# A change to a kernel

A Trainium2 kernel in Tile. Each change is traced through the code before it is run; then its result is given, and at the end why.

## The inputs

From the reference program:

~~~python
D_MODEL = 1024
BATCH = 1
SEQ = 1024
DEPTH = 1
CHUNK = 128
GM_GROUPS = 8
GM_WIDTH = 512
GM_GROUP_DIM = GM_WIDTH // GM_GROUPS
N_HEADS = 8
N_KV_HEADS = 2
HEAD_DIM = 64
Q_PER_KV = N_HEADS // N_KV_HEADS
Q_WIDTH = N_HEADS * HEAD_DIM
KV_WIDTH = N_KV_HEADS * HEAD_DIM
WINDOW = 128
BLOCK = 128
N_BRANCH = 2
D_FF = ((-(-8 * D_MODEL // 3) + 255) // 256) * 256
IN_WIDTH = 2 * GM_WIDTH + Q_WIDTH + 2 * KV_WIDTH + N_BRANCH * D_MODEL
N_MOD = 6
EPS = 1e-6
NEG_INF = -1e30
kernel_name = "hybrid_gmlp_swa_alibi_adaln_encoder"
_drawn_inputs = setup_inputs
def setup_inputs(seed: int = 0) -> dict:
    key = jax.random.key(seed)
    ks = jax.random.split(key, 20)
    f32 = jnp.float32
    def nrm(k, shape, scale):
        return jax.random.normal(k, shape, f32) * scale
    def gain(k, shape):
        return 1.0 + 0.02 * jax.random.normal(k, shape, f32)
    L, D = DEPTH, D_MODEL
    return {
        "x": nrm(ks[0], (BATCH, SEQ, D), 1.0),
        "c": nrm(ks[1], (BATCH, D), 1.0),
        "w_ada": nrm(ks[2], (L, D, N_MOD * D), 0.5 * D ** -0.5),
        "b_ada": nrm(ks[3], (L, N_MOD * D), 0.02),
        "norm1_g": gain(ks[4], (L, D)),
        "w_in": nrm(ks[5], (L, D, IN_WIDTH), D ** -0.5),
        "gm_v_g": gain(ks[6], (L, GM_WIDTH)),
        "gm_w_s": nrm(ks[7], (L, GM_GROUPS, CHUNK, CHUNK), CHUNK ** -0.5),
        "gm_b_s": gain(ks[8], (L, GM_GROUPS, CHUNK)),
        "q_norm_g": gain(ks[9], (L, HEAD_DIM)),
        "k_norm_g": gain(ks[10], (L, HEAD_DIM)),
        "attn_sink": nrm(ks[11], (L, N_HEADS), 0.5),
        "w_a": nrm(ks[12], (L, GM_WIDTH, D), GM_WIDTH ** -0.5),
        "w_b": nrm(ks[13], (L, Q_WIDTH, D), Q_WIDTH ** -0.5),
        "w_o": nrm(ks[14], (L, D, D), D ** -0.5),
        "norm2_g": gain(ks[15], (L, D)),
        "w_ffn_in": nrm(ks[16], (L, D, 2 * D_FF), D ** -0.5),
        "w_ffn_out": nrm(ks[17], (L, D_FF, D), D_FF ** -0.5),
    }
def setup_inputs(seed=0):
    import zlib
    import numpy as np
    out = dict(_drawn_inputs(seed))
    spreads = {}
    factors = {'b_ada': 2.792,
     'norm1_g': 8.0,
     'gm_v_g': 8.0,
     'gm_b_s': 8.0,
     'q_norm_g': 8.0,
     'k_norm_g': 8.0,
     'attn_sink': 8.0,
     'norm2_g': 8.0}
    for name, (base, spread) in spreads.items():
        noise = np.random.default_rng([zlib.crc32(name.encode()), seed]).standard_normal(out[name].shape)
        drawn = base * np.exp(spread * noise) if base else spread * noise
        out[name] = __import__('jax').numpy.asarray(drawn.astype(out[name].dtype))
    for name, factor in factors.items():
        out[name] = (out[name] * factor).astype(out[name].dtype)
    return out
~~~

## The kernel

This version passes the check below. Parts that the changes do not touch are left out, as marked.

~~~python
from contextlib import ExitStack
import concourse.bass as bass
import concourse.tile as tile
from concourse import mybir
from concourse.masks import make_identity
from concourse._compat import with_exitstack
F32 = mybir.dt.float32
F32R = mybir.dt.float32r
BF16 = mybir.dt.bfloat16
AF = mybir.ActivationFunctionType
ALU = mybir.AluOpType
AX = mybir.AxisListType
PSUM = bass.MemoryType.PSUM
P = 128
D = 1024
S = 1024
KT = D // P
HALF = 512
NT = HALF // P
NB = S // P
GW = 512
GROUPS = 8
HD = 64
NH = 8
NKV = 2
QPK = NH // NKV
DFF = 2816
NF = DFF // P
EPS = 1e-6
NEG = -1e30
UNIT = 1024
FA, FB, FC = 2, 1, 4
# ... lines 33 to 39 stand in the diff
    WAIT = {"V": 0.08, "A": 0.08, "T": 0.4, "G": 0.1, "load": 3.5, "pair": 4.8, "row": 4.6, "none": 0.0, "store": 4.0}
    def __init__(self):
        self.ops, self.last, self.users = [], {}, {}
    def add(self, eng, cost, fn, reads=(), writes=()):
        n = len(self.ops)
        deps = set()
        for r in reads:
            if r in self.last:
                deps.add(self.last[r])
        for w in writes:
            deps.update(self.users.get(w, ()))
            if w in self.last:
                deps.add(self.last[w])
        for r in reads:
            self.users.setdefault(r, []).append(n)
        for w in writes:
            self.last[w], self.users[w] = n, []
        self.ops.append((eng, self.COST[cost], fn, deps, self.WAIT.get(cost, self.WAIT.get(eng))))
    def order(self, free):
        n = len(self.ops)
        late = [1e9] * n
        t = 0.0
        for i, (eng, cost, *_) in enumerate(self.ops):
            if eng == "T":
                late[i] = t
                t += cost
        for i in reversed(range(n)):
            for j in self.ops[i][3]:
                late[j] = min(late[j], late[i] - self.ops[j][1] - self.ops[j][4])
        queues = {e: [i for i in range(n) if self.ops[i][0] == e] for e in "VATDG"}
        now = {e: free.get(e, 0.0) for e in queues}
        done, start = {}, {}
        while len(start) < n:
            best = None
            for e, q in queues.items():
                for i in q[:1] if e in "TD" else q:
# ... lines 76 to 92 left out
def kernel_body(
    ctx: ExitStack,
    tc: tile.TileContext,
    xA: bass.AP,
    xB: bass.AP,
    xT: bass.AP,
# ... lines 99 to 115 left out
):
# ... lines 117 to 129 left out
    V, A, G, T = (Engine(e) for e in (nc.vector, nc.scalar, nc.gpsimd, nc.tensor))
# ... lines 131 to 138 left out
    psum = ctx.enter_context(pool("psum", 4, space=PSUM))
# ... lines 140 to 144 left out
        return psum.tile([P, 512], F32, tag="mm", name=nm("mm"))
    def at_bank():
        return psum.tile([P, 512], F32, tag="at", name=nm("at"))
# ... lines 148 to 164 left out
    def load(dst, src):
        ins = nc.sync.dma_start(dst, src)
        if not manual[0]:
            tc.keep_in_program_order(ins)
# ... lines 169 to 179 left out
    def raw_unit(src, halves=False):
        r = wpool.tile([P, UNIT], F32, tag="raw", name=nm("raw"))
        if halves:
            load(r.rearrange("p (h c) -> p h c", h=2),
                 src.rearrange("(h a) (b c) -> (a b) h c", h=2, b=2))
        else:
            load(r, src)
# ... lines 187 to 192 left out
        (eng or V).tensor_tensor(l, r, h.bitcast(F32), op=ALU.subtract)
        return h, l
    def mm3(out, a, b, first, last):
        T.matmul(out, a[0], b[0], start=first, stop=False)
        T.matmul(out, a[0], b[1], start=False, stop=False)
        T.matmul(out, a[1], b[0], start=False, stop=last)
    ident = const.tile([P, P], F32, tag="ident", name="ident")
    make_identity(nc, ident)
    ones = const.tile([P, P], F32, tag="ones", name="ones")
    V.memset(ones, 1.0)
    zeros = const.tile([P, P], F32R, tag="zeros", name="zeros")
    V.tensor_scalar(zeros, ones, 0.0, None, op0=ALU.mult)
# ... lines 205 to 208 left out
    epsc = const.tile([P, 1], F32, tag="epsc", name="epsc")
    V.memset(epsc, EPS)
# ... lines 211 to 214 left out
    def load_cond():
        load(cc[:, :80], cols)
    def silu_rows():
        pcs = [at_bank() for _ in range(2)]
        for i in range(KT):
            T.transpose(pcs[i // 4][:, (i % 4) * P : (i % 4 + 1) * P],
# ... lines 221 to 233 left out
    def ada_dot(r, col, cast=None, then=None, dot=None):
        c1 = slice(col, col + 1)
        if dot is None:
            dot = acc_mod[:, c1]
            V.scalar_tensor_tensor(out=r, in0=r, scalar=1.0, in1=silu_c, op0=ALU.mult, op1=ALU.mult,
                                   accum_out=dot)
# ... lines 240 to 249 left out
        A.activation(mod[:, c1], dot, AF.Identity, bias=added[:, c1], scale=factor)
    def ada_pair(k):
        r = midt(F32, 2)
        if k > 3:
            load(r.rearrange("p a b -> p (a b)"), w_ada1[k])
        else:
            for i in range(2):
                load(r[:, i, :], blocks(w_ada1[k])[i])
        return r
    x1d = dram.tile([D, S], F32, tag="x1d", name="x1d")
    hd = dram.tile([2, D, HALF], F32, tag="hd", name="hd")
    cd = dram.tile([P, D], F32, tag="cd", name="cd")
    pd = dram.tile([2, KT, 2, P, HALF], F32, tag="pd", name="pd")
    md = dram.tile([2, PLAIN_GATES * P, HALF], F32, tag="md", name="md")
    NP = NF // 2
    wS = dram.tile([NP, P, 4 * HALF], F32, tag="wS", name="wS")
    tA = dram.tile([NP, P, 4 * HALF], F32, tag="tA", name="tA")
    tB = dram.tile([NP, P, 4 * HALF], F32, tag="tB", name="tB")
    sO = dram.tile([KT // 2, P, 4 * HALF], F32, tag="sO", name="sO")
    sF = dram.tile([READY, P, 4 * HALF], F32, tag="sF", name="sF")
    apool_ctx = ExitStack()
    apool = apool_ctx.enter_context(pool("apool"))
    attp = apool_ctx.enter_context(pool("attp", 6))
    silu_c = apool.tile([P, D], F32, tag="silu_c", name="silu_c")
    rows = apool.tile([P, GW + 2 * HD + NH], F32, tag="rows", name="rows")
    vgain, gq, gk = rows[:, :GW], rows[:, GW : GW + HD], rows[:, GW + HD : GW + 2 * HD]
    sinkb = rows[:, GW + 2 * HD :]
    gqk = apool.tile([P, HD], F32, tag="gqk", name="gqk")
    nsink = apool.tile([P, NH], F32, tag="nsink", name="nsink")
    bias = apool.tile([P, NH, 384], BF16, tag="bias", name="bias")
    def attention_constants():
        load(rows, rowv.partition_broadcast(P))
        tc.keep_in_program_order(V.scalar_tensor_tensor(
            out=gqk, in0=gq, scalar=HD ** -0.5, in1=gk, op0=ALU.mult, op1=ALU.mult))
        V.tensor_scalar(nsink, sinkb, -1.0, None, op0=ALU.mult)
    def bias_base():
        d0, d1 = tmp()[:, :384], tmp()[:, :384]
        G.iota(d0, pattern=[[1, 384]], base=-P, channel_multiplier=-1,
# ... lines 288 to 301 stand in the diff
    def keep_going(bank, one, zero, n):
        for _ in range(n):
            T.matmul(bank, zero, one.unsqueeze(1).to_broadcast([P, 4, P]), start=False, stop=False)
    def rstd(sums, n, r):
        ms = sm(5, "ms")
        V.tensor_scalar(ms[:, :n], sums, 1.0 / D, EPS, op0=ALU.mult, op1=ALU.add)
        G.tensor_tensor(r[:, :n], ms[:, :n], nhalf[:, :n], op=ALU.pow)
    def col_rstd(ss, n, r):
        pt = at_bank()
        for i in range(n):
            T.matmul(pt[:, i : i + 1], ss[:, i * P : (i + 1) * P], ones[:, 0:1], start=True, stop=True)
        rstd(pt[:, :n], n, r)
    def spread(r, n):
        bc = at_bank()
        for i in range(n):
            T.transpose(bc[:, i * P : (i + 1) * P], r[:, i : i + 1].to_broadcast([P, P]), ident)
        return bc[:, : n * P]
    def ss_tile():
        return small.tile([P, 640], F32, tag="ss", name=nm("ss"), bufs=1)
    rcol = [const.tile([P, 5], F32, tag=f"rcol{i}", name=f"rcol{i}") for i in range(4)]
    def sumsq(src, first, ss):
        if first:
            A.activation(ss, src, AF.Square)
        else:
            q = tmp()
            A.activation(q, src, AF.Square)
            V.tensor_tensor(ss, ss, q, op=ALU.add)
    def modulate(src, rb, k, sc, sh, hH, hL, dst):
        shift = mod[:, sh + k : sh + k + 1]
        V.scalar_tensor_tensor(out=dst, in0=src, scalar=mod[:, sc + k : sc + k + 1], in1=rb,
                               op0=ALU.mult, op1=ALU.mult)
        A.activation(hH, dst, AF.Identity, bias=shift)
        V.scalar_tensor_tensor(out=hL, in0=dst, scalar=shift, in1=hH.bitcast(F32),
                               op0=ALU.add, op1=ALU.subtract)
    def split(src, dh, dl, eng=None):
        A.copy(dh, src)
        (eng or V).tensor_tensor(dl, src, dh.bitcast(F32), op=ALU.subtract)
    def kv_norms(banks, n):
        ms = sm(10, "kms")
        i = 0
        for bk, w in banks:
            m = w // 256
            kk = tmp()[:, : 2 * P].rearrange("p (t c) -> p t c", c=P)
            A.activation(kk[:, :m, :], bk[:, :w].rearrange("p (t c) -> p t c", c=256)[:, :, :P],
                         AF.Square)
# ... lines 347 to 367 left out
    def k_transpose(i, kds):
        n = len(kds)
        pt = at_bank()
        for h in range(NKV):
            for a, kd in enumerate(kds):
                o = (h * n + a) * P
                T.transpose(pt[:, o : o + P], kd[:, h].rearrange("p a b -> p (a b)"), ident)
# ... lines 375 to 378 left out
    def q_norm(q):
        qq = tmp()
        A.activation(qq, q, AF.Square)
        ms = sm(NH, "qms")
        V.tensor_reduce(out=ms, in_=qq.rearrange("p (h d) -> p h d", d=HD), axis=AX.X, op=ALU.add)
        V.tensor_scalar(ms, ms, 1.0 / HD, EPS, op0=ALU.mult, op1=ALU.add)
        r = sm(NH, "qrs")
        G.tensor_tensor(r, ms, nhalf[:, :NH], op=ALU.pow)
        return r
    def q_mult(q, r):
        q3 = q.rearrange("p (h d) -> p h d", d=HD)
        V.tensor_tensor(q3, q3, r.unsqueeze(2).to_broadcast([P, NH, HD]), op=ALU.mult)
# ... lines 391 to 400 left out
    def q_transpose(qhls, qdst):
        for g, qhl in enumerate(qhls):
            pt = at_bank()
            for j in range(4):
                T.transpose(pt[:, j * P : (j + 1) * P].bitcast(F32R),
# ... lines 406 to 412 left out
    def scores(b, koff, kv, qs):
# ... lines 414 to 418 left out
        for j in range(QPK):
            h = kv * QPK + j
            ps = at_bank()
            T.matmul(ps[:, :n], qs[:, h, :], kbuf[:, 0, kv, kc], start=True, stop=False)
            T.matmul(ps[:, :n], qs[:, h, :], kbuf[:, 1, kv, kc], start=False, stop=True)
            lb = attp.tile([P, 384], F32, tag="lb", name=nm("lb"), bufs=8)[:, :n]
            V.tensor_tensor_reduce(
                out=lb, in0=ps[:, :n], in1=bias[:, h, c0 : c0 + n], op0=ALU.add,
                op1=ALU.min, scale=-1.0, scalar=nsink[:, h : h + 1], accum_out=nmx[:, j : j + 1],
# ... lines 428 to 430 left out
    def exps(lbs, nmx, es, kv):
        V.tensor_tensor(es, sinkb[:, kv * QPK : (kv + 1) * QPK], nmx, op=ALU.add)
        den = sm(QPK, "den")
        for j in range(QPK):
            act[0] = after(A.activation(lbs[j], lbs[j], AF.Exp, bias=nmx[:, j : j + 1], scale=-1.0,
                                        accum_out=den[:, j : j + 1]), act[0])
        act[0] = after(A.activation(es, es, AF.Exp), act[0])
        return den
    def normalise(lbs, es, den):
        V.tensor_tensor(den, den, es, op=ALU.add)
        V.reciprocal(den, den)
        for j in range(QPK):
            V.tensor_scalar(lbs[j], lbs[j], den[:, j : j + 1], None, op0=ALU.mult)
    def transposed(lbs):
        pts = []
        for c in range(0, lbs[0].shape[-1], P):
            pt = at_bank()
            for j in range(QPK):
                T.transpose(pt[:, j * P : (j + 1) * P], lbs[j][:, c : c + P], ident)
# ... lines 450 to 454 left out
    def values(b, koff, kv, pts, vts, i, oH, oL):
        lo = window(b, koff)[0]
        po = at_bank()
        for sb, pt in enumerate(pts):
            vt = vts[lo + sb]
            for e in range(2):
                T.matmul(po, vt[:, kv, :], pt[e], start=sb + e == 0,
# ... lines 462 to 477 left out
    def merged_sums(p):
        t = mid.tile([P, 2048], F32, tag="mid", name=nm("wo"))
        for i in range(2):
            load(t[:, i * UNIT : (i + 1) * UNIT], w_o[2 * p + i])
        a11, a12, a21, a22 = (t[:, i * HALF : (i + 1) * HALF] for i in range(4))
# ... lines 483 to 498 left out
    def ada_late(r, col, row):
        V.scalar_tensor_tensor(out=r, in0=r, scalar=1.0, in1=row, op0=ALU.mult, op1=ALU.mult,
                               accum_out=acc_mod[:, col : col + 1])
        if col % 4 == 3:
            b = slice(col - 3, col + 1)
            if col < SH2:
                V.scalar_tensor_tensor(out=mod[:, b], in0=acc_mod[:, b], scalar=0.5, in1=base[:, b],
                                       op0=ALU.mult, op1=ALU.add)
            elif SC2 <= col < GT2:
                V.tensor_tensor(mod[:, b], acc_mod[:, b], g2c[:, col - SC2 - 3 : col - SC2 + 1], op=ALU.mult)
                V.tensor_tensor(mod[:, b], mod[:, b], base[:, b], op=ALU.add)
            else:
                V.tensor_tensor(mod[:, b], acc_mod[:, b], bada[:, b], op=ALU.add)
    def ada_next(n, row=None):
        for i in range(n):
            col = ada_queue.pop(0)
            if row is None or i:
                r = raw_unit(w_ada2[col - GT1])
            else:
                r = fps[0].tile([P, UNIT], F32, tag="ru", name=nm("ru"))
                load(r, w_ada2[col - GT1])
            ada_late(r, col, silu_c if row is None else row)
    def ada_load():
        r = midt(F32, 2)
        for i in range(2):
            col = ada_queue.pop(0)
            load(r[:, i, :], w_ada2[col - GT1])
            ada_loaded.append((r[:, i, :], col))
    def halo_mod(xh, k):
        A.activation(xh[:, k, :], xh[:, k, :], AF.Identity, scale=mod[:, SC1 + k : SC1 + k + 1],
                     bias=mod[:, SH1 + k : SH1 + k + 1])
    def x_rows(hf, k):
        return xB[k * P : (k + 1) * P, :] if hf else xA[:, k * HALF : (k + 1) * HALF]
    def half(hf):
        base = hf * NT
        koff = 0 if hf == 0 else NT - 1
        if hf == 0:
            in_order[0] = True
# ... lines 537 to 543 stand in the diff
                     xA[:, k * HALF : (k + n) * HALF])
                if k == 2:
                    load_cond()
            hd_store = lambda q, f: f(
                hd[0, q * HALF : (q + 1) * HALF, :].rearrange("(a p) t -> p a t", p=P), xt2[q])
            r = ada_pair(0)
            wq0, wk0 = (wpool.tile([P, UNIT], F32, tag="raw", name=nm("raw")) for _ in range(2))
            r1 = midt(F32, 2)
            load(r1[:, 0, :], blocks(w_ada1[1])[0])
            wq_half, wk_half = (blocks(w[0]) for w in (w_q, w_kv))
            load(wq0[:, :512], wq_half[0])
            load(wk0[:, :512], wk_half[0])
            load(r1[:, 1, :], blocks(w_ada1[1])[1])
# ... lines 557 to 563 stand in the diff
            sqs = [midt(F32, 4) for _ in range(2)]
            sq = [sqs[k // 4][:, k % 4, :] for k in range(KT)]
            add = lambda i, j: V.tensor_tensor(sq[i], sq[i], sq[j], op=ALU.add)
            square = lambda k: A.activation(sq[k], xt[k], AF.Square)
            def square_dve(k):
                V.tensor_tensor(sq[k], xt[k], xt[k], op=ALU.mult)
            def column_sums(q, last=False):
                for i in range(NT):
                    T.matmul(total[:, i * P : (i + 1) * P], q[:, i * P : (i + 1) * P], ones,
                             start=False, stop=last and i == NT - 1)
            square(0)
            square(1)
            add(0, 1)
            square(2)
            A.activation(silu_col, ccol, AF.Silu)
            cond = silu_rows()
            column_sums(sq[0])
            square(3)
            ada_base(V)
            add(2, 3)
            column_sums(sq[2])
            square_dve(5)
            square(4)
            add(4, 5)
            column_sums(sq[4])
            square(6)
            square_dve(7)
            silu_cond(cond)
            add(6, 7)
            column_sums(sq[6], True)
            root = sm(5, "ms")
            A.activation(root[:, :NT], total.rearrange("p (a b) -> p a b", b=P)[:, :, 0], AF.Sqrt, scale=1.0 / D, bias=epsc)
            wq, wk = ([wpool.tile([P, UNIT], F32R, tag=x, name=nm(x)) for x in ("wh", "wl")]
                      for _ in range(2))
            ada_dot(r[:, 0, :], SC1)
            V.reciprocal(rcol[0][:, :NT], root[:, :NT])
# ... lines 600 to 605 left out
            for i in range(NT):
                T.transpose(rp[:, i * P : (i + 1) * P], rcol[0][:, i : i + 1].to_broadcast([P, P]), ident)
            tot4 = at_bank()
            dot1 = tot4[:, 2 * P : 3 * P]
            for i in range(KT):
                T.matmul(dot1, r1[:, 0, i * P : (i + 1) * P], silu_col[:, i : i + 1].to_broadcast([P, P]),
# ... lines 612 to 616 left out
            in_order[0] = True
        nkv = NT + 1 - 2 * hf
        qps = [mm_bank() for _ in range(NT)]
        late = []
        if hf == 1:
            kbk = [at_bank() for _ in range(3)]
            kps = [kbk[t][:, :256] for t in range(nkv)]
        for k in range(KT):
            if hf == 0:
                x = xt[k]
                sh = mod[:, SH1 + k : SH1 + k + 1]
                if k < KT - 1:
                    r = ada_pair(k + 1) if k else r1
                V.scalar_tensor_tensor(
                    out=x, in0=x, scalar=mod[:, SC1 + k : SC1 + k + 1],
                    in1=rb if k else rp, op0=ALU.mult, op1=ALU.mult)
                A.activation(hH[k // 4][:, k % 4, :], x, AF.Identity, bias=sh)
                def low_part(w, w0, cs):
                    V.tensor_tensor(w[1][:, cs], w0[:, cs], w[0][:, cs].bitcast(F32), op=ALU.subtract)
                if k == 0:
                    first_cols, last_cols = slice(0, 512), slice(512, UNIT)
                    V.tensor_copy(wq[0][:, first_cols], wq0[:, first_cols])
                    low_part(wq, wq0, first_cols)
                    A.copy(wk[0][:, first_cols], wk0[:, first_cols])
                elif k == 1:
                    low_part(wk, wk0, first_cols)
                    low_part(wq, wq0, last_cols)
                elif k == 2:
                    low_part(wk, wk0, last_cols)
                if k:
                    for w, w0 in lows:
                        low_part(w, w0, slice(0, UNIT))
                lows = []
                if k == 0:
                    rb = ss_tile()[:, :HALF]
# ... lines 652 to 661 stand in the diff
                    for a in range(b.start, b.stop):
                        halo_mod(xh, a)
                    A.copy(hl4[:, b, :], xh[:, b, :])
                def halo_low(b):
                    V.tensor_tensor(hl4[:, b.start + KT : b.stop + KT, :], xh[:, b, :],
                                    hl4[:, b, :].bitcast(F32), op=ALU.subtract)
                def halo_products(b, wk):
                    for a in range(b.start, b.stop):
                        o = (a % 4) * 256
                        mm3(kps[NT], (hl4[:, a, :], hl4[:, KT + a, :]),
# ... lines 672 to 693 stand in the diff
                if k == 0:
                    A.copy(wq[0][:, last_cols], wq0[:, last_cols])
                elif k == 1:
# ... lines 697 to 706 stand in the diff
                        wk = w_next
                    else:
                        wq_next = w_next
                if k == KT - 2:
                    load(cd, silu_c)
                if k == KT - 1:
                    hd_store(0, load)
            elif k == 0:
                wq, wk = early.pop(0), early.pop(0)
            if hf == 1:
                if k in (0, 2, 4):
                    wq_raw = raw_unit(w_q[k // 2 + 1])
                if k == 2:
                    wk_raw = raw_unit(w_kv[1])
                if k == 4:
                    wk = unit(None, V, wk_raw)
                if k in (1, 3, 5):
                    wq_next = unit(None, V, wq_raw)
                for _ in range((0, 3, 3, 2, 2, 2, 2, 2)[k]):
                    ada_late(*ada_loaded.pop(0), silu_c)
                if k < 7:
                    ada_load()
            sts = [(hH[k // 4][:, k % 4, t * P : (t + 1) * P], hL[k // 4][:, k % 4, t * P : (t + 1) * P])
                   for t in range(NT)]
            ksts = sts if hf == 0 else sts[1:]
            oq, ok = (k % 2) * 512, (k % 4) * 256
            q_parts = [(qps[t], sts[t], wq, oq, 512, True, True) for t in range(NT)]
            k_parts = [(kps[t], ksts[t], wk, ok, 256, hf == 1, hf == 1 or t % 2)
                       for t in range(len(ksts))]
            for group in ((q_parts, k_parts) if hf == 1 and k == 4 else (q_parts + k_parts,)):
                if hf == 0:
                    if k == 4:
                        passes, late = [(e, q_parts) for e in range(3)], [(e, k_parts) for e in range(3)]
                    elif k == 0:
                        passes, late = [(0, group), (2, group), (1, q_parts)], [(1, k_parts)]
                    else:
                        passes, late = [(0, q_parts)] + late + [(0, k_parts), (1, group), (2, group)], []
                elif k == 0:
                    passes = [(e, part) for part in (q_parts[:3], q_parts[3:], k_parts) for e in (None, 2)]
# ... lines 746 to 765 stand in the diff
        if hf == 0:
            attention_constants()
            hd_store(1, ordered_store)
        vts = {}
        if hf == 1:
            G.tensor_copy(kbuf[:, :, :, 0 : 2 * P], kbuf[:, :, :, 3 * P : 5 * P].bitcast(F32))
            vts[0], vts[1] = halo_v[3], halo_v[4]
        qs = [midt(F32R, 16), midt(F32R, 16)]
        wvs = [unit(w_v[0], V)]
        in_order[0] = True
        qraw = midt(F32, 4)
# ... lines 777 to 788 stand in the diff
            for t in range(NT):
                cols = slice(t * P, (t + 1) * P)
                mm3(vps[t], (hH[k // 4][:, k % 4, cols], hL[k // 4][:, k % 4, cols]),
                     (wv[0][:, o : o + 512], wv[1][:, o : o + 512]), k == 0, k == KT - 1)
        srcs = [w_u[k] for k in range(4)] + [w_gb[0], w_ga[0], w_gb[1], w_ga[1], w_s]
        srcs += [w_ab[0], w_ab[1]]
        units = []
        ups = []
        gates0 = []
        due = [0]
        def prepare(eng=G):
            if srcs:
                units.append(unit(srcs.pop(0), eng))
        def begin_unit():
            r = raw_unit(srcs.pop(0))
            h, l = (wpool.tile([P, UNIT], F32R, tag=x, name=nm(x)) for x in ("wh", "wl"))
            A.copy(h, r)
            units.append((h, l))
            return lambda: V.tensor_tensor(l, r, h.bitcast(F32), op=ALU.subtract)
        def prepare_due():
            for _ in range(due[0]):
                prepare()
            due[0] = 0
        def gate_part(wg, pg, ks):
            for k in ks:
                kc = slice(k * P, (k + 1) * P)
                mm3(pg, (wg[0][:, kc], wg[1][:, kc]),
                    (hH[k // 4][:, k % 4, :], hL[k // 4][:, k % 4, :]), k == 0, k == KT - 1)
        def gate(wg):
            pg = mm_bank()
            gate_part(wg, pg, range(KT))
            return pg
        def u_filler(k, ts):
            wu = units[k // 2]
            if not ups:
                ups.extend(mm_bank() for _ in range(NT))
            o = (k % 2) * 512
            for t in ts:
                cols = slice(t * P, (t + 1) * P)
                mm3(ups[t], (hH[k // 4][:, k % 4, cols], hL[k // 4][:, k % 4, cols]),
                     (wu[0][:, o : o + 512], wu[1][:, o : o + 512]), k == 0, k == KT - 1)
            if k == KT - 1:
                for t in ts:
                    A.copy(ut[:, t, :], ups[t])
            if k % 2 and ts[-1] == NT - 1:
                due[0] += 1
        def gate_filler(i, ks):
            if ks[0] == 0:
                gates0.append(mm_bank())
            gate_part(units[4 + i], gates0[i], ks)
            if ks[-1] == KT - 1 and i < 2:
                due[0] += 1
        fillers = [(u_filler, k, (t, t + 1)) for k in range(KT) for t in (0, 2)]
        fillers += [(gate_filler, i, (k, k + 1)) for i in range(4) for k in range(0, KT, 2)]
        def fill(n):
            for _ in range(n):
                if fillers:
                    f = fillers.pop(0)
# ... lines 847 to 854 stand in the diff
        if hf == 0:
            halo_v.update(vts)
        v_product(1)
        wvs.append(unit(w_v[2], V))
        qr += [q_norm(qraw[:, t, :]) for t in range(2, NT)]
        kdt = mid.tile([P, 2048], F32, tag="mid", name=nm("kd")).rearrange(
            "p (t h a d) -> p t h a d", h=NKV, a=2, d=HD)
        scale_k = lambda ts: [k_scale(kraw[t], kr[:, 2 * t : 2 * t + 2], kdt[:, t]) for t in ts]
        turn_k = lambda t, n: k_transpose(t + 2 * hf, [kdt[:, i] for i in range(t, t + n)])
        scale_k((0, 1))
        v_product(2)
        q_mult(qraw[:, 0, :], qr[0])
        v_product(3)
        q0 = q_split(qraw[:, 0, :])
        turn_k(0, 2)
        scale_k(range(2, nkv))
        wvs.append(unit(w_v[3], V))
        q_mult(qraw[:, 1, :], qr[1])
        v_product(4)
        vH = midt(F32R, GROUPS)
        vL = midt(F32R, GROUPS)
        ut = midt(F32, NT)
        oH = midt(F32R, 4)
        oL = midt(F32R, 4)
        gH = midt(F32R, 4)
        gL = midt(F32R, 4)
        def q_step(s):
            i, kv = work[s]
            return scores(base + i, koff, kv, qs[i // 2][:, (i % 2) * 8 : (i % 2) * 8 + 8, :])
        work = [(i, kv) for i in range(NT) for kv in range(NKV)]
        nw = len(work)
        for t in range(NT):
            if t == NT - 1:
                den = exps(*sc, work[0][1])
                end_unit = begin_unit()
            q_transpose(q0, qs[t // 2][:, (t % 2) * 8 : (t % 2) * 8 + 8, :])
            if t < NT - 1:
# ... lines 892 to 894 left out
                if t == NT - 2:
                    A.activation(sm(QPK, "es"), ones[:, :QPK], AF.Exp)
                    sc = q_step(0)
                v_product(5 + t)
# ... lines 899 to 915 left out
        for s in range(nw):
# ... lines 917 to 921 left out
            if hf == 0:
# ... lines 923 to 926 left out
                if 0 < s <= NT:
                    row = raw_unit(xT[(s - 1) * P : s * P, :])
                    A.activation(row, row, AF.Square, accum_out=ssn[:, s - 1 : s])
# ... lines 930 to 938 left out
            if s == nw - 1:
                for vg in vgs:
                    act[0] = after(A.activation(vg, vg, AF.Gelu_apprx_tanh), act[0])
                for t, vg in enumerate(vgs[:3]):
                    V.tensor_tensor_reduce(
                        out=stream("hs"), in0=vg, in1=vg, op0=ALU.mult, op1=ALU.add,
                        scale=1.0, scalar=0.0, accum_out=vr[:, t : t + 1])
# ... lines 946 to 948 left out
            if s == nw - 1:
                A.activation(stream("hs"), vgs[3], AF.Square, accum_out=vr[:, 3:])
# ... lines 951 to 960 left out
        for t, vg in enumerate(vgs):
            cs = slice(t * HD, (t + 1) * HD)
            v3 = vg.rearrange("p (g d) -> p g d", d=HD)
            A.activation(vH[:, :, cs], v3, AF.Identity, scale=vr[:, t : t + 1])
# ... lines 965 to 989 left out
        def gate_act(pg):
            sg = tmp()
            A.activation(sg, pg, AF.Tanh, scale=0.5)
# ... lines 993 to 995 left out
        for ct in range(4):
            pt = at_bank()
            for t in range(NT):
                T.transpose(pt[:, t * P : (t + 1) * P], ut[:, t, ct * P : (ct + 1) * P], ident)
# ... lines 1000 to 1005 left out
        for d in range(KT):
# ... lines 1007 to 1024 left out
            if hf == 1 and d < 3:
                for t, h, q in (tokens_raw[:2], tokens_raw[2:3], tokens_raw[3:])[d]:
                    load(t, hd[h, q * HALF : (q + 1) * HALF, :].rearrange("(a p) t -> p a t", p=P))
            wab = wabs[d]
            ms = []
            for j, (o, br) in enumerate(((512, (oH, oL)), (0, (gH, gL)))):
# ... lines 1031 to 1035 left out
                if hf == 0 and (d, j) == (5, 0):
                    rb = spread(rcol[1], NT)
# ... lines 1038 to 1058 left out
            if d < 4:
                if d == 0:
                    rstd(ssn[:, :NT], NT, rcol[1])
                    xs = [midt(F32, 4), midt(F32, 4)]
                    for q in range(2):
                        load(xs[q], xB[q * HALF : (q + 1) * HALF, :].rearrange("(a p) t -> p a t", p=P))
            if d == 4:
                h_next.extend([[hid(), hid()], [hid(), hid()]])
# ... lines 1067 to 1076 left out
    Q = HALF
# ... lines 1078 to 1080 left out
        V.tensor_tensor(l, src, h.bitcast(F32), op=ALU.subtract)
# ... lines 1082 to 1094 left out
    def tokens_begin():
        x0, x1, m0, m1 = (midt(F32, 4) for _ in range(4))
        tokens_raw.extend(((m0, 1, 0), (x0, 0, 0), (x1, 0, 1), (m1, 1, 1)))
# ... lines 1098 to 1106 left out
        def t2_sum(k):
# ... lines 1108 to 1110 left out
            A.activation(b22h[:, k, :], x1[:, k, :], AF.Identity, bias=shift(k + 4))
# ... lines 1112 to 1179 left out
    def multiply(w, part, t, o, first):
        for k in range(4):
# ... lines 1182 to 1184 left out
            for j, (p, q) in enumerate(((h, x), (h, y), (l, x))):
                T.matmul(o, p, q, start=first and k + j == 0, stop=k == 3 and j == 2,
                         skip_group_check=True)
    def gate_products(hH, hL):
# ... lines 1189 to 1191 left out
        def load_p(d):
            out = {}
            if d < KT:
                for hf in (0, 1):
                    for g in (0, 1):
                        t = out[hf, g] = stream("xs" if hf else "hs")
                        load(t, pd[hf, d, g])
# ... lines 1199 to 1202 left out
        tokens.extend(tokens_late)
# ... lines 1204 to 1207 left out
        def ready_load(f):
            t = mid.tile([P, 2048], F32, tag="mid", name=nm("rf"))
            for i, w in enumerate((w_gate, w_up)):
                load(t[:, i * UNIT : (i + 1) * UNIT], w[f])
            ready.append(t)
        def ready_sum(f, n):
            t = ready[f]
            a11, a12, a21, a22 = (t[:, i * HALF : (i + 1) * HALF] for i in range(4))
            out, a, b = ((a22, a21, a22), (a21, a11, a21), (a11, a22, a11), (a12, a11, a12))[n]
            V.tensor_tensor(out, a, b, op=ALU.add)
            if n == 3:
                for i, q in enumerate((a11, a22, a12, a21)):
                    store(sF[f][:, i * HALF : (i + 1) * HALF], q)
# ... lines 1221 to 1226 left out
        for d in GD:
            banks = {}
            for i, (u, part, t, b, first) in enumerate(STEPS):
# ... lines 1230 to 1294 left out
                if i == 1:
                    V.tensor_tensor(s, bank, s, op=ALU.add)
                    A.activation(s, s, AF.Tanh, scale=0.5)
                elif i == 4:
                    V.tensor_tensor(c22, bank, c22, op=ALU.add)
                    A.activation(c22, c22, AF.Tanh, scale=-0.5)
# ... lines 1301 to 1303 left out
                elif i == 5:
                    V.tensor_tensor(v, bank, v, op=ALU.add)
                    A.activation(v, v, AF.Tanh, scale=0.5)
                    if d == KT - 1:
                        t1_low(1)
                elif i == 6:
                    c21 = tmp()
                    A.activation(c21, bank, AF.Tanh, scale=-0.5)
# ... lines 1312 to 1318 left out
    def out_products(merged):
# ... lines 1320 to 1332 left out
        add = plan.add
# ... lines 1334 to 1340 left out
            add("V", "v512", lambda: V.tensor_tensor(t[1][:, k, :], src[:, k, :],
                                                     t[0][:, k, :].bitcast(F32), op=ALU.subtract),
                [f"{sname}{k}", f"{name}h{k}"], [f"{name}l{k}"])
# ... lines 1344 to 1363 left out
        def fetch(key, parts):
            r = f"raw{count['raw'] % 3}"
            count["raw"] += 1
            def go():
                tiles[key] = wpool.tile([P, UNIT], F32, tag="raw", name=nm("raw"))
                for cs, src in parts:
                    load(tiles[key][:, cs], src)
            add("D", "load" if len(parts) == 1 else "pair", go, [], [r])
            return r
        def make(key, parts, to=None):
# ... lines 1374 to 1383 left out
            add("V", "v1024", lambda: split_low(tiles[key], *units[key]), [r, w + "h"], [w + "l"])
            names[key] = w
        names, fetched = {}, {}
        lo_, hi_, all_ = slice(0, HALF), slice(HALF, UNIT), slice(0, UNIT)
        def need(kind, p):
            if kind == "0":
                make((kind, p), [(all_, w_o[2 * p])])
            elif kind == "B":
                make((kind, p), [(cs, w_o[2 * (p + i) + 1][:, HALF:]) for i, cs in enumerate((lo_, hi_))])
            else:
                i = "AC".index(kind)
                make((kind, p), [(cs, sO[p][:, (2 * j + i) * HALF : (2 * j + i + 1) * HALF])
# ... lines 1396 to 1403 left out
        def product(p, name):
# ... lines 1405 to 1413 left out
            add("T", "mm", go, [w + "h", w + "l"] + [f"{t}{x}{k}" for x in "hl" for k in KS],
                ["b" + str(p) if b == "b" else "a" + str(p)])
        def accumulate(get, tn, p, b, sc, d, through=False):
            bank = f"{'b' if b == 'b' else 'a'}{p}"
            if through:
# ... lines 1419 to 1421 left out
                def copy():
                    tiles[key] = tmp()
                    A.activation(tiles[key], banks[p, b], AF.Identity, scale=sc[:, d : d + 1])
# ... lines 1425 to 1437 left out
        def square(get, tn, hf, d):
            if hf not in seen:
                seen.add(hf)
                def go():
                    sq[hf] = ss_tile()[:, :HALF]
                    A.activation(sq[hf], get(), AF.Square)
                add("A", "a512", go, [tn], ["ss"])
            else:
# ... lines 1446 to 1448 left out
                def go():
                    tiles[key] = tmp()
                    A.activation(tiles[key], get(), AF.Square)
                add("A", "a512", go, [tn], [q])
                add("V", "v512", lambda: V.tensor_tensor(sq[hf], sq[hf], tiles[key], op=ALU.add),
                    [q], ["ss"])
            add("G", "store", lambda: store(x1d[d * P : (d + 1) * P, hf * HALF : (hf + 1) * HALF], get()),
# ... lines 1456 to 1459 left out
        for p in range(NPAIR):
            add("D", "load", lambda p=p: load(c11[p], x_rows(0, 2 * p)), [], [f"c{p}"])
# ... lines 1462 to 1475 left out
        def new_rows(hf, q, old):
# ... lines 1477 to 1480 left out
            add("D", "none", go, [], [f"{old}{k}" for k in KS] + [f"{'gh'[hf]}{d}" for d in range(4 * q, 4 * q + 4)])
            for d in range(4 * q, 4 * q + 4):
                if hf or d % 2:
                    add("D", "row", lambda d=d: load(row(hf, d), x_rows(hf, d)), [], [rn(hf, d)])
        def even_rows(q):
            for d in (4 * q, 4 * q + 2):
                add("D", "row", lambda d=d: load(row(0, d), x1d[d * P : (d + 1) * P, :HALF]),
# ... lines 1488 to 1496 left out
        for n, (p, name) in enumerate(second):
# ... lines 1498 to 1506 left out
            elif n == 7:
                add("D", "none", new_firsts, [], [f"T2{x}{k}" for x in "hl" for k in KS]
# ... lines 1509 to 1526 left out
        def col_sums():
            norm["pt"] = at_bank()
            for i in range(NT):
                T.matmul(norm["pt"][:, i : i + 1], sq[0][:, i * P : (i + 1) * P], ones[:, 0:1],
                         start=True, stop=True)
        def root_ms():
            norm["ms"] = sm(5, "ms")
            V.tensor_scalar(norm["ms"][:, :NT], norm["pt"][:, :NT], 1.0 / D, EPS, op0=ALU.mult, op1=ALU.add)
        def root():
            G.tensor_tensor(rcol[2][:, :NT], norm["ms"][:, :NT], nhalf[:, :NT], op=ALU.pow)
        def spread_out():
            norm["rb"] = spread(rcol[2], NT)
# ... lines 1539 to 1545 left out
        def norm_high(k):
            x, hi, _, shift = second_norm(k)
            A.activation(hi, x, AF.Identity, bias=shift)
# ... lines 1549 to 1553 left out
        for n, (p, name) in enumerate(third):
            product(p, name)
            if n == 0:
                add("T", "few", col_sums, ["ss"], ["pt"])
                add("V", "small", root_ms, ["pt"], ["ms"])
                add("G", "pow", root, ["ms"], ["rcol"])
            elif n == 1:
                add("T", "few", spread_out, ["rcol"], ["rb"])
# ... lines 1562 to 1575 left out
        for q in range(2):
            add("T", "mm", None, [f"h{x}{k}" for x in "hl" for k in range(4 * q, 4 * q + 4)]
                + [names["g", 0] + x for x in "hl"], [])
        add("T", "few", None, ["ss"], [])
        plan.run({"V": 4.9, "A": 3.6, "T": 0.0})
        sums.extend((sq[0], sq[1]))
        early.extend(units[k, i] for k in "fg" for i in range(2))
# ... lines 1583 to 1714 left out
        V.tensor_tensor(out, a, b, op=ALU.add)
# ... lines 1716 to 1721 left out
        V.scalar_tensor_tensor(out=x[:, k, :], in0=x[:, k, :], scalar=mod[:, SC2 + col : SC2 + col + 1],
                               in1=rb, op0=ALU.mult, op1=ALU.mult)
# ... lines 1724 to 1728 left out
    def t2_sum(k):
        V.scalar_tensor_tensor(out=X0[:, k, :], in0=X1[:, k, :], scalar=SHA(k + 4),
                               in1=X0[:, k, :], op0=ALU.add, op1=ALU.add)
        A.activation(T2[0][:, k, :], X0[:, k, :], AF.Identity, scale=-1.0)
    def t2_low(k):
        V.scalar_tensor_tensor(out=T2[1][:, k, :], in0=X0[:, k, :], scalar=-1.0,
                               in1=T2[0][:, k, :].bitcast(F32), op0=ALU.mult, op1=ALU.subtract)
    def t34_sum(q, k):
        m = h2m[q][:, k, :]
        V.scalar_tensor_tensor(out=m, in0=X0[:, k, :], scalar=SHA(k + 4 * q), in1=m,
                               op0=ALU.subtract, op1=ALU.subtract)
# ... lines 1740 to 1742 left out
        V.scalar_tensor_tensor(out=t[1][:, k, :], in0=X1[:, k, :], scalar=SHA(k + 4),
                               in1=t[0][:, k, :].bitcast(F32), op0=ALU.add, op1=ALU.subtract)
    def b22_high(k):
        A.activation(BLK["B22"][0][:, k, :], X1[:, k, :], AF.Identity, bias=SHA(k + 4))
# ... lines 1747 to 1781 left out
    def prepare(to, n=99):
# ... lines 1783 to 1821 left out
    with tc.manual_schedule():
# ... lines 1823 to 1835 left out
        col_rstd(sums[1], NT, rcol[3])
# ... lines 1837 to 1841 left out
        rb = spread(rcol[3], NT)
# ... lines 1843 to 1856 left out
        for f, i in steps:
# ... lines 1858 to 1886 left out
            if f >= EARLY:
# ... lines 1888 to 1890 left out
                if e < NP and p == 5:
                    later.extend(lambda e=e, p=p: out_sums(e, p) for p in range(4))
# ... lines 1893 to 1903 left out
        def load_acc(q, hf):
            acc[q][hf] = midt(F32, 4)
            pool_dma(acc[q][hf], x1d[q * HALF : (q + 1) * HALF, hf * HALF : (hf + 1) * HALF]
                .rearrange("(a p) t -> p a t", p=P))
        def load_first_acc(d):
            if d == 0:
                acc[0][0] = midt(F32, 4)
            dma(acc[0][0][:, d, :], x1d[d * P : (d + 1) * P, :HALF])
        def put(q, hf, d, cs=slice(0, Q)):
            (dma if (q, hf) == (0, 1) else pool_dma)(
                outT[(4 * q + d) * P : (4 * q + d + 1) * P, hf * HALF + cs.start : hf * HALF + cs.stop],
# ... lines 1915 to 1954 left out
        def step_mm(n, d, cs=slice(0, Q), out=None):
# ... lines 1956 to 1961 left out
            for j, (p, q) in enumerate(((0, 0), (0, 1), (1, 0))):
                T.matmul(o[:, cs], w[p][:, ds], w[q][:, ts], start=opens and j == 0,
# ... lines 1964 to 2008 left out
def _layout(inputs):
# ... lines 2010 to 2016 left out
    def col(v):
        return v.reshape(-1, 128).T
    a = {k: np.asarray(v) for k, v in inputs.items()}
    x = a["x"][0]
    xt = x.T
# ... lines 2022 to 2024 left out
    ada = a["w_ada"][0].T.reshape(6, 8, 128, 1024)
# ... lines 2026 to 2035 left out
    out = {
        "xA": np.concatenate([xt[:, t].reshape(8, 128, -1).transpose(1, 0, 2).reshape(128, -1)
                              for t in (slice(0, 512), slice(512, 640))], axis=1),
        "xB": xt[:, 512:],
        "xT": x[512:],
        "cols": np.concatenate([col(a["b_ada"][0]), col(a["norm1_g"][0]), col(a["norm2_g"][0]),
                                a["gm_b_s"][0].T, col(a["c"][0])], axis=1),
# ... lines 2043 to 2060 left out
def kernel(**inputs):
# ... lines 2062 to 2076 left out
    return _np.ascontiguousarray(got.T)[None]
~~~

## The check

Each version is built for the chip and then run in the instruction-level simulator with its race detector on. The run must end, and the outputs must be finite and agree with the reference within bounds. A version can fail by a data race, a semaphore race, a deadlock, NaN or inf, wrong values, a read of memory that it has not written, or a refusal by the build. The simulator fills memory that was never written with NaN and refuses most reads of bytes that still belong to an earlier tile. Tile gives a tile its slot at its first write; tiles of one tag take their slots in the order in which the code first writes them, while other ready work may be reordered; a deadlock over slots is found when the kernel is built. The race detector takes semaphore waits and drains, with what follows from them, as order. Queue order serves between TensorE's matmuls and transposes, except in the row-tile case below; on another engine it does not order a compute instruction's write after an earlier compute instruction's read, whatever the distance. It also counts as data races, when nothing orders them, two engines on one PSUM bank and 32-partition quadrant, reads included; two matmuls from different row tiles of one tiling mode into one bank and quadrant; and two Pool instructions in which different Q7 cores both read or both write the same 16 partitions, the cores being counted from each operand's start partition. A wait on an engine's compute instruction covers its earlier compute instructions. Most reads of SBUF or PSUM bytes last written under another tensor's name are refused, padding included.

## Change 1, to the kernel above

~~~diff
--- before.py
+++ after.py
@@ -33,7 +33,8 @@
 PLAIN_GATES = 2
 READY = 2
 ZEROS = (9, 1)
-BIAS = 4
+BIAS = 2
+FAR = 1e33
 class Plan:
     COST = {"v512": 0.6, "v1024": 1.14, "p512": 0.66, "a512": 0.52, "a1024": 0.95, "small": 0.2,
             "load": 0.4, "pair": 0.8, "row": 0.4, "none": 0.0, "store": 0.6, "mm": 2.72, "few": 0.45, "pow": 1.5}
@@ -288,14 +289,16 @@
                allow_small_or_imprecise_dtypes=True)
         V.tensor_scalar(d1, d0, -1.0, None, op0=ALU.mult)
         V.tensor_tensor(d0, d0, d1, op=ALU.max)
-        V.tensor_scalar(d1, d0, float(P), NEG, op0=ALU.is_gt, op1=ALU.mult)
-        return d0, d1
-    def build_bias(d0, d1, heads):
-        for h in heads:
-            V.scalar_tensor_tensor(
-                out=bias[:, h, :], in0=d0, scalar=-(2.0 ** -(h + 1)), in1=d1, op0=ALU.mult,
-                op1=ALU.add,
-            )
+        V.tensor_scalar(d1, d0, float(P), FAR, op0=ALU.is_gt, op1=ALU.mult)
+        V.tensor_tensor(d0, d0, d1, op=ALU.add)
+        return d0
+    def build_bias(dist):
+        for h in range(NH):
+            slope = -(2.0 ** -(h + 1))
+            if h < BIAS:
+                A.mul(bias[:, h, :], dist, slope)
+            else:
+                V.tensor_scalar(bias[:, h, :], dist, slope, None, op0=ALU.mult)
     kbuf = apool.tile([P, 2, NKV, 5 * P], F32R, tag="kbuf", name="kbuf")
     def open_bank(bank, one, zero):
         T.matmul(bank, zero, one.unsqueeze(1).to_broadcast([P, 4, P]), start=True, stop=False)
@@ -537,7 +540,7 @@
             xt2 = [midt(F32, 4) for _ in range(2)]
             xt = [xt2[k // 4][:, k % 4, :] for k in range(KT)]
             halo = midt(F32, 16)
-            xh, qh = halo[:, :KT, :], halo[:, KT:, :]
+            xh, rows_h = halo[:, :KT, :], halo[:, KT:, :].rearrange("p a b -> p (a b)")
             hl4 = midt(F32R, 16)
             for k, n in ((0, 2), (2, 2), (4, 2), (6, 1), (7, 1)):
                 load(xt2[k // 4][:, k % 4 : k % 4 + n, :].rearrange("p a b -> p (a b)"),
@@ -557,7 +560,7 @@
             load(wq0[:, 512:], wq_half[1])
             base_bias = bias_base()
             A.activation(sm(QPK, "es"), ones[:, :QPK], AF.Silu)
-            build_bias(*base_bias, range(BIAS))
+            build_bias(base_bias)
             total = at_bank()
             open_bank(total, zeros, zeros)
             keep_going(total, zeros, zeros, ZEROS[0])
@@ -652,10 +655,6 @@
                     A.copy(rb, rp)
                     kbk.append(at_bank())
                     kps = [kbk[t // 2][:, (t % 2) * 256 : (t % 2 + 1) * 256] for t in range(nkv)]
-                elif k == 2:
-                    A.activation(qh, xh, AF.Square)
-                elif k == 3:
-                    A.activation(root[:, NT:], tot4[:, 0:1], AF.Sqrt, scale=1.0 / D, bias=epsc)
                 def halo_four(b):
                     V.tensor_tensor(xh[:, b, :], xh[:, b, :],
                                     tot4[:, P : 2 * P].unsqueeze(1).to_broadcast([P, 4, P]), op=ALU.mult)
@@ -672,22 +671,21 @@
                             [w[:, o : o + 256] for w in wk], a == 0, a == KT - 1)
                 fours = slice(0, 4), slice(4, 8)
                 if k == KT // 2:
+                    wk_halo = wk
+                elif k == KT - 2:
+                    load(rows_h, xT[:P, :])
+                    load(xh.rearrange("p a b -> p (a b)"), xA[:, KT * HALF :])
+                elif k == KT - 1:
                     halo_four(fours[0])
-                    wk_halo = wk
-                elif k == KT - 1:
-                    halo_four(fours[1])
                 src = w_kv[1] if k == 4 else w_q[(k + 1) // 2] if k % 2 and k < KT - 1 else None
                 if src is not None:
                     raw = raw_unit(src)
                     w_next = [wpool.tile([P, UNIT], F32R, tag=x, name=nm(x)) for x in ("wh", "wl")]
                 if k == 1:
                     load(wk0[:, 512:], wk_half[1])
-                    load(xh.rearrange("p a b -> p (a b)"), xA[:, KT * HALF :])
                 cast = (w_next[0], raw) if src is not None else None
                 if k < KT - 1:
                     ada_dot(r[:, 0, :], SC1 + k + 1, cast, dot=None if k else dot1[:, :1])
-                if k == 3:
-                    V.reciprocal(rcol[0][:, NT:], root[:, NT:])
                 V.scalar_tensor_tensor(out=hL[k // 4][:, k % 4, :], in0=x, scalar=sh,
                                        in1=hH[k // 4][:, k % 4, :].bitcast(F32),
                                        op0=ALU.add, op1=ALU.subtract)
@@ -697,10 +695,13 @@
                     A.copy(wk[0][:, last_cols], wk0[:, last_cols])
                 if k < KT - 1:
                     ada_dot(r[:, 1, :], SH1 + k + 1)
-                if k == KT - 1:
-                    build_bias(*base_bias, range(BIAS, NH))
-                if k in (KT // 2, KT - 1):
-                    halo_low(fours[k == KT - 1])
+                if k == KT - 2:
+                    A.activation(rows_h, rows_h, AF.Square, accum_out=root[:, NT:])
+                    A.activation(root[:, NT:], root[:, NT:], AF.Sqrt, scale=1.0 / D, bias=epsc)
+                    V.reciprocal(rcol[0][:, NT:], root[:, NT:])
+                elif k == KT - 1:
+                    halo_low(fours[0])
+                    halo_four(fours[1])
                 if src is not None:
                     lows.append((w_next, raw))
                     if k == 4:
@@ -746,20 +747,15 @@
                 else:
                     passes = ((None, group), (2, group))
                 for p, (e, part) in enumerate(passes):
-                    if (hf, k, p) == (0, 2, 1):
-                        for a in range(KT):
-                            T.matmul(tot4[:, 0:1], qh[:, a, :], ones[:, 0:1], start=a == 0, stop=a == KT - 1)
-                    elif (hf, k, p) == (0, 3, len(passes) - 1):
+                    if (hf, k, p) == (0, KT - 1, 0):
                         T.transpose(tot4[:, P : 2 * P], rcol[0][:, NT:].to_broadcast([P, P]), ident)
                     for ps, st, w, o, n, first, last in part:
                         for e1 in ((0, 1) if e is None else (e,)):
                             T.matmul(ps, st[e1 // 2], w[e1 % 2][:, o : o + n],
                                      start=k + e1 == 0 and first,
                                      stop=bool(k == KT - 1 and e1 == 2 and last))
-            if hf == 0 and k == KT // 2:
+            if hf == 0 and k == KT - 1:
                 halo_products(fours[0], wk_halo)
-            if hf == 0 and k == KT - 1:
-                halo_products(fours[1], wk)
             if k % 2 == 1 and k < KT - 1:
                 wq = wq_next
         in_order[0] = False
@@ -777,12 +773,14 @@
         for t in range(NT):
             (V.tensor_copy if t % 2 else A.copy)(qraw[:, t, :], qps[t])
         kraw, banks = [], []
-        for b in range(3):
+        def copy_k(b):
             w = 512 if hf == 0 and b < 2 else 256
             r = attp.tile([P, 512], F32, tag="pt", name=nm("kraw"), bufs=6)
             (V.tensor_copy if b % 2 else A.copy)(r[:, :w], kbk[b][:, :w])
             banks.append((r, w))
-            kraw += [r[:, i : i + 256] for i in range(0, w, 256)]
+            kraw.extend(r[:, i : i + 256] for i in range(0, w, 256))
+        for b in range(2 + hf):
+            copy_k(b)
         def v_product(k):
             wv = wvs[k // 2]
             o = (k % 2) * 512
@@ -847,8 +845,13 @@
                     f[0](*f[1:])
         vps = [mm_bank() for _ in range(NT)]
         wvs.append(unit(w_v[1], V))
+        if hf == 0:
+            halo_low(fours[1])
+        v_product(0)
+        if hf == 0:
+            halo_products(fours[1], wk)
+            copy_k(2)
         kr = kv_norms(banks, nkv)
-        v_product(0)
         qr = [q_norm(qraw[:, t, :]) for t in range(2)]
         for t in range(nkv):
             vts[t + 2 * hf] = v_tile(kraw[t][:, P : 2 * P])
~~~

### Trace

1. Hunks in the diff's order.
   - Constants: `BIAS` 4 to 2, new `FAR = 1e33`.
   - `bias_base`/`build_bias`: one distance tile; bf16 `bias` built by ScalarE for heads 0-1 and by VectorE for heads 2-7.
   - `halo[:, KT:, :]` is renamed `rows_h`, viewed as [128, 1024].
   - The call ahead of `total` becomes `build_bias(base_bias)`, and the second call, at k=7, goes.
   - The `qh` square (k=2) and the Sqrt of `tot4[:, 0:1]` (k=3) go.
   - Halo loads move to k=6. `halo_four(fours[0])` moves from k=4 to k=7. `wk_halo` is still bound at k=4. The reciprocal at k=3 goes.
   - Row statistic at k=6; `halo_low(fours[0])` and `halo_four(fours[1])` at k=7.
   - The `tot4[:, 0:1]` matmuls go; the transpose into `tot4[:, P:2P]` moves from k=3, last pass, to k=7, pass 0. First halo products at the end of k=7.
   - `copy_k` becomes a function; bank 2 is copied later for hf=0.
   - Second halo products come after `v_product(0)`.

2. Bias arithmetic. Could 1e33 overflow? `d1` is 0 or 1e33, and `d0 + d1` is the exact distance wherever the mask is zero. Times the slope, head 0 gives -5e32 and head 7 gives -3.9e30, both within fp32 and bf16 range. After the sign flip and min, the exponent's argument is hugely negative and exp gives 0. Unmasked values are distance times a power of two, as before. All operands are SBUF, legal on both engines, and all 8 heads are written. This closes.

3. `rows_h` source. `xT` is `x[512:]`, so `xT[:P, :]` is tokens 512 to 639 by 1024 features. `xA[:, KT * HALF :]` holds the transpose of those same tokens. `halo` is 16 by 128 floats, and its upper half flattens to 1024 contiguous columns, matching the load. The row sum of squares per partition is then the per-token sum the old ones-matmul gave.

4. Statistic at k=6. The Square writes `root[:, NT:]` through `accum_out`; `root` has 5 columns and NT=4, so this is one column. Sqrt with scale 1/D and bias `epsc`, then the reciprocal into `rcol[0][:, NT:]`, follow in program order. The Trainium skill warns that an accumulator output used by the next ScalarE operation with no semaphore is read stale; Tile tracks this RAW dependency on the same tile and emits the wait. The values are right.

5. Who writes `tot4[:, P : 2 * P]` before `halo_four` reads it? `halo_four` runs at once when called:
   `V.tensor_tensor(xh[:, b, :], xh[:, b, :], tot4[:, P : 2 * P].unsqueeze(1)...)`.
   By hand over k:
   - k=0 to 3: no halo call and no transpose.
   - k=4: only `wk_halo = wk`; there is no `halo_four` and no transpose.
   - k=6: the loads, Square, Sqrt and reciprocal. The pass loop tests `(hf, k, p) == (0, KT - 1, 0)`, which is (0, 6, 0) against (0, 7, 0), so there is no transpose.
   - k=7, body: `elif k == KT - 1: halo_four(fours[0])` reads columns 128-255 of `tot4`. After the `hL` write come `halo_low(fours[0])` and `halo_four(fours[1])`, which reads the same columns again.
   - k=7, pass loop, later in the same trip: p=0 matches and `T.transpose(tot4[:, P : 2 * P], ...)` is issued for the first time.
   
   So both reads precede the write in program order.

6. Could the scheduler move the transpose ahead? Tile derives dependencies from the order in which accesses are traced. A read traced first and a write traced second give a WAR edge: the transpose waits for `halo_four`. Reordering of ready work cannot turn this into RAW, so the misordering holds on every schedule.

7. Could something else have filled these columns? The printed writes to `tot4` are `dot1 = tot4[:, 2 * P : 3 * P]`, columns 256-383, and the transpose. The former `tot4[:, 0:1]` matmuls touched only column 0, and are gone. Lines 612 to 616 are left out after the `dot1` matmul; no printed line points to a write of columns 128-255 there. In the previous version the transpose came at the end of k=3 and the first `halo_four` at k=4, so the order was right there.

8. What do these 512 bytes per partition hold? Printed "at" requests before `tot4` include `total` and the two `pcs` banks, and `rp` is a bank of its kind; with 4 slots `tot4` probably lies on a bank used earlier. The columns then belong to an earlier tile, or were never written and hold NaN. Either is a read of bytes this tile has not written, before any value reaches `kbuf`.

9. `wk_halo` lifetime. It now lives until the end of k=7. From k=5 the live "wh" units are the k=0 kv unit, the k=3 q unit, the k=4 kv unit and the k=5 q unit, four in all. With three slots, the k=5 unit would wait for halo products that sit behind k=6 matmuls on TensorE, a cycle found at build. The count of `wpool` is left out. With four from a free pool it fits. This stays possible but unsupported.

10. Remaining places. `halo_products(fours[0], wk_halo)` opens `kps[NT]` with a=0, and the second call closes it with a=7 after `v_product(0)`. `copy_k(2)` follows, before `kv_norms` reads `banks`. `wk` still names the k=4 unit. For hf=1, `range(2 + hf)` copies 3 banks. `halo_mod` at k=7 needs `mod` column 7, produced at k=6. These close.

11. Weighing. The certain fault is step 5: two VectorE reads of `tot4` columns 128-255 ahead of their only printed write. The slot cycle of step 9 would come earlier, at build, but rests on an unseen count. The forecast is a refused read of bytes not written under this tile.

Verdict before the run: it reads memory that it has not written, or goes out of bounds (chance of passing: 4 in 100).

### Result

The version read memory that it had not written, or went out of bounds.

~~~text
RuntimeError: Attempt to read data for psum tensor at_25_239 (id: 7) accessed memory that's potentially conflicting with
  - at_12_161 (line 148, id: 1)
~~~

## Trying a fix

Step 5 found this fault. The refused read of at_25_239 (id 7) is `halo_four` reading `tot4` before its transpose; at_12_161 (id 1) is likely `total`, whose bank the fifth printed "at" request inherits with 4 slots, as step 8 expected.

~~~diff
--- before.py
+++ after.py
@@ -748,5 +748,5 @@
                     passes = ((None, group), (2, group))
                 for p, (e, part) in enumerate(passes):
-                    if (hf, k, p) == (0, KT - 1, 0):
+                    if (hf, k, p) == (0, KT - 2, len(passes) - 1):
                         T.transpose(tot4[:, P : 2 * P], rcol[0][:, NT:].to_broadcast([P, P]), ident)
                     for ps, st, w, o, n, first, last in part:
~~~

The reciprocal is traced in the body at k=6, the transpose then comes in the last pass of k=6, and both `halo_four` calls follow at k=7, so they read columns written under `tot4`. The transpose needs nothing from k=7, so it adds no cycle. The risks left are unseen slot counts: `wk_halo` holds its "wh" slot longer, `halo` lives up to the v products and `hl4` into them. The build already passed with those lifetimes, which weighs for a pass. Chance of passing: 85 in 100.

The patched version passed the check.

The run confirms that the order was the fault; the patched version was not run on a chip. The patch cures it. TensorE now meets the wait for the row statistic before the last k=6 pass, not before k=7. Moving the halo calls behind the k=7 transpose would be another place. "the fifth printed "at" request" is false: three printed requests precede `tot4`, so its own is the fourth. With the left-out requests of `rp` and of the first two `kbk` banks counted too, it is the seventh.

## Why change 1 failed

The deciding rule comes from the check: most reads of bytes that still belong to an earlier tile are refused, as this VectorE read was. Before the change, the transpose in the last pass of k=3 came ahead of the first `halo_four` at k=4, and that order protected both reads. By the code a chip would be harmed too: the halo columns would be scaled by leftover PSUM data instead of the token factors (not run).

The trace in hindsight. The forecast was right. Steps 5 and 6 hold and decide it. Step 8 left two outcomes open, an earlier tile's bytes or NaN; the message settles the earlier tile. Its remark that `rp` "is a bank of its kind" rested on left-out lines, as did step 7 for the lines after the `dot1` matmul. Step 9 guessed at the hidden slot count of `wpool`; the patched version keeps the same four live "wh" units, so its slot cycle does not arise. Its wait with three slots was not established either: the k=3 q unit is last read by the k=5 products, so its slot comes free ahead of the halo products. The patched version also keeps the bias arithmetic of step 2 and the row statistic of steps 3 and 4.

To carry over. When a software-pipelined step is moved between trips of a loop, check for each moved read whether its producer stands in the loop body or in a later inner loop of the same trip, and list both in program order.
